# A change to a kernel

A Trainium2 kernel in Tile for eight cores. Each change is traced through the code before it is run; then its result is given, and at the end why.

## The inputs

From the reference program:

~~~python
D_MODEL = 1024
BATCH = 1
SEQ = 2048
DEPTH = 1
CHUNK = 64
POOL_WIDTH = D_MODEL // 2
POOL_WINDOWS = (2, 4, 8, 16)
N_POOL_GROUPS = len(POOL_WINDOWS)
POOL_GROUP = POOL_WIDTH // N_POOL_GROUPS
SB_WIDTH = D_MODEL - POOL_WIDTH
SB_HEAD_DIM = 64
SB_HEADS = SB_WIDTH // SB_HEAD_DIM
Q_BLOCK = 128
D_FF = 4 * D_MODEL
PLE_DIM = 256
IN_WIDTH = POOL_WIDTH + 3 * SB_WIDTH
EPS = 1e-6
kernel_name = "hybrid_pool_stickbreaking_block"
_drawn_inputs = setup_float32
def setup_float32(seed: int = 0) -> dict:
    key = jax.random.key(0)
    ks = jax.random.split(key, 20)
    f32 = jnp.float32
    def nrm(k, shape, fan_in):
        return jax.random.normal(k, shape, f32) * (fan_in ** -0.5)
    def gain(k, shape):
        return 1.0 + 0.05 * jax.random.normal(k, shape, f32)
    return {
        "x": jax.random.normal(ks[0], (BATCH, SEQ, D_MODEL), f32),
        "p": jax.random.normal(ks[1], (DEPTH, BATCH, SEQ, PLE_DIM), f32),
        "g_mix_pre": gain(ks[2], (DEPTH, D_MODEL)),
        "w_in": nrm(ks[3], (DEPTH, D_MODEL, IN_WIDTH), D_MODEL),
        "w_pool": nrm(ks[4], (DEPTH, N_POOL_GROUPS, POOL_GROUP, POOL_GROUP), POOL_GROUP),
        "pool_scale": gain(ks[5], (DEPTH, POOL_WIDTH)),
        "g_sb": gain(ks[6], (DEPTH, SB_WIDTH)),
        "w_out": nrm(ks[7], (DEPTH, D_MODEL, D_MODEL), D_MODEL),
        "g_mix_post": gain(ks[8], (DEPTH, D_MODEL)),
        "g_mlp_pre": gain(ks[9], (DEPTH, D_MODEL)),
        "w_up": nrm(ks[10], (DEPTH, D_MODEL, D_FF), D_MODEL),
        "w_down": nrm(ks[11], (DEPTH, D_FF, D_MODEL), D_FF),
        "g_mlp_post": gain(ks[12], (DEPTH, D_MODEL)),
        "w_ple_gate": nrm(ks[13], (DEPTH, D_MODEL, D_MODEL), D_MODEL),
        "w_ple_proj": nrm(ks[14], (DEPTH, PLE_DIM, D_MODEL), PLE_DIM),
        "g_ple": gain(ks[15], (DEPTH, D_MODEL)),
    }
def setup_float32(seed=0):
    import zlib
    import numpy as np
    out = dict(_drawn_inputs(seed))
    spreads = {}
    factors = {}
    for name, (base, spread) in spreads.items():
        noise = np.random.default_rng([zlib.crc32(name.encode()), seed]).standard_normal(out[name].shape)
        drawn = base * np.exp(spread * noise) if base else spread * noise
        out[name] = __import__('jax').numpy.asarray(drawn.astype(out[name].dtype))
    for name, factor in factors.items():
        out[name] = (out[name] * factor).astype(out[name].dtype)
    return out
def setup_inputs():
    return {k: jnp.asarray(v).astype(jnp.bfloat16) for k, v in setup_float32(0).items()}
~~~

## The kernel

This version passes the check below. Lines that stand in the diff are not repeated here, as marked.

~~~python
import numpy as np
import ml_dtypes
import concourse.bass as bass
from concourse import mybir
BF = mybir.dt.bfloat16
F32 = mybir.dt.float32
AF = mybir.ActivationFunctionType
ALU = mybir.AluOpType
GROUPS = [list(range(8))]
EPS = 1e-6
WINDOWS = (2, 4, 8, 16)
def input_shard_spec():
    return {}
def _tables():
    stat = np.zeros((128, 256), np.float32)
    stat[:, :128] = np.eye(128)
    t = np.arange(128)
    stat[:, 128:] = np.where(t[None, :] < t[:, None], 0.0, -30000.0)
    per = np.zeros((8, 128, 68), np.float32)
    for r in range(8):
        for g, w in enumerate(WINDOWS):
            cnt = np.minimum(128 * r + np.arange(16) + 1, w)
            per[r, :, g * 16:(g + 1) * 16] = (1.0 / cnt)[None, :]
        per[r, :, 64] = 1.0
        if r == 0:
            per[r, :16, 64] = 0.0
    return stat.astype(ml_dtypes.bfloat16), per
def kernel(tc, ins, outs):
    nc = tc.nc
    x, p, out = ins["x"], ins["p"], outs[0]
    stat_np, per_np = _tables()
    stat_d = nc.inline_tensor(stat_np, name="stat_tab")
    per_d = nc.inline_tensor(per_np, name="per_tab")
# ... lines 34 to 51 stand in the diff
        dmask = stat[:, 128:256]
        grow = cst.tile([24, 128], BF, name="grow")
        nc.scalar.dma_start(out=grow[0:8, :], in_=ins["g_mix_pre"][0].rearrange("(k p) -> k p", p=128))
        nc.scalar.dma_start(out=grow[8:16, :], in_=ins["g_mlp_pre"][0].rearrange("(k p) -> k p", p=128))
# ... lines 56 to 83 stand in the diff
        nc.gpsimd.memset(zero[:], 0.0)
# ... lines 85 to 143 stand in the diff
            cc.wait_inc(sem, i1 + i2, acquire=[rqk[T][:], rv[T][:]])
# ... lines 145 to 313 stand in the diff
~~~

## The check

Each version is built for the chip and then run in the instruction-level simulator with its race detector on. The run must end, and the outputs must be finite and agree with the reference within bounds. A version can fail by a data race, a semaphore race, a deadlock, NaN or inf, wrong values, a read of memory that it has not written, or a refusal by the build. The simulator fills memory that was never written with NaN and refuses most reads of bytes that still belong to an earlier tile. Tile gives a tile its slot at its first write; tiles of one tag take their slots in the order in which the code first writes them, while other ready work may be reordered; a deadlock over slots is found when the kernel is built.

## Change 1, to the kernel above

~~~diff
--- before.py
+++ after.py
@@ -34,18 +34,19 @@
     pid = nc.sync.partition_id()
     from contextlib import ExitStack
     with ExitStack() as st:
-        def pool(name, bufs=1):
-            return st.enter_context(tc.sbuf_pool(name=name, bufs=bufs))
-        cst = pool("cst")
+        cst = st.enter_context(tc.sbuf_pool(name="cst", bufs=1))
+        wk = st.enter_context(tc.sbuf_pool(name="wk", bufs=1))
+        big = st.enter_context(tc.sbuf_pool(name="big", bufs=1))
         ps = st.enter_context(tc.psum_pool(name="ps", bufs=1))
-        ring = pool("ring", 6)
-        wk = pool("wk")
+        SLOT = 8192
+        def place(slot, shape, dt, name, byte=0, bufs=1):
+            return big.tile(shape, dt, name=name, tag=name, bufs=bufs, offset=slot * SLOT + byte)
+        def psum(shape, dt, tag):
+            bufs = {"z": 2, "tr": 1, "o": 1, "acc": 1, "mm": 2}[tag]
+            return ps.tile(shape, dt, name=tag, tag=tag, bufs=bufs)
         xt = [cst.tile([128, 1024], BF, name=f"x{T}") for T in range(2)]
-        xh = wk.tile([32, 1024], BF, name="xh")
+        xh = place(4, [32, 1024], BF, "xh", 6144)
         nc.sync.dma_start(out=xt[0][:], in_=x[0, bass.ds(pid * 128, 128), :])
-        nc.sync.dma_start(out=xt[1][:], in_=x[0, bass.ds(pid * 128 + 1024, 128), :])
-        nc.sync.dma_start(out=xh[0:16, :], in_=x[0, bass.ds((pid * 128 + 2032) % 2048, 16), :])
-        nc.sync.dma_start(out=xh[16:32, :], in_=x[0, bass.ds(pid * 128 + 1008, 16), :])
         stat = cst.tile([128, 256], BF, name="stat")
         nc.scalar.dma_start(out=stat[:], in_=stat_d[:, :])
         ident = stat[:, 0:128]
@@ -56,28 +57,50 @@
         nc.scalar.dma_start(out=grow[16:20, :], in_=ins["g_sb"][0].rearrange("(k p) -> k p", p=128))
         nc.scalar.dma_start(out=grow[20:24, :], in_=ins["pool_scale"][0].rearrange("(k p) -> k p", p=128))
         w_in = ins["w_in"][0].rearrange("(k p) n -> p k n", p=128)
-        def wtile():
-            return ring.tile([128, 8, 512], BF, name="w", tag="w")
+        w_up = ins["w_up"][0].rearrange("(k p) n -> p k n", p=128)
+        w_dn = ins["w_down"][0].rearrange("(f j p) n -> f p j n", p=128, j=4)
+        w_gt = ins["w_ple_gate"][0].rearrange("(k p) n -> p k n", p=128)
         win = []
-        for lo in (512, 1024, 1536, 0):
-            w = wtile()
+        def load_win(lo, slot):
+            w = place(slot, [128, 8, 512], BF, f"win{slot}")
             nc.sync.dma_start(out=w[:], in_=w_in[:, :, lo:lo + 512])
             win.append(w)
+        load_win(512, 0)
+        nc.sync.dma_start(out=xt[1][:], in_=x[0, bass.ds(pid * 128 + 1024, 128), :])
+        load_win(1024, 1)
+        nc.sync.dma_start(out=xh[0:16, :], in_=x[0, bass.ds((pid * 128 + 2032) % 2048, 16), :])
+        nc.sync.dma_start(out=xh[16:32, :], in_=x[0, bass.ds(pid * 128 + 1008, 16), :])
         per = cst.tile([128, 68], F32, name="per")
         nc.sync.dma_start(out=per[:], in_=per_d[bass.ds(pid, 1), :, :].rearrange("o p c -> (o p) c"))
-        gbc = {}
-        for n in ("g_mix_post", "g_mlp_post", "g_ple"):
-            gbc[n] = cst.tile([128, 1024], BF, name=n)
-            nc.scalar.dma_start(out=gbc[n][:], in_=ins[n][0:1, :].partition_broadcast(128).rearrange("p o c -> p (o c)") if False else ins[n][0, :].partition_broadcast(128))
+        load_win(1536, 2)
+        load_win(0, 3)
         wpool = cst.tile([128, 4, 128], BF, name="wpool")
-        nc.scalar.dma_start(out=wpool[:], in_=ins["w_pool"][0].rearrange("g c d -> c g d"))
-        pt = [wk.tile([128, 256], BF, name=f"pt{T}") for T in range(2)]
+        nc.sync.dma_start(out=wpool[:], in_=ins["w_pool"][0].rearrange("g c d -> c g d"))
+        pt = [place(4, [128, 256], BF, f"pt{T}", 4608 + 512 * T) for T in range(2)]
         for T in range(2):
             nc.sync.dma_start(out=pt[T][:], in_=p[0, 0, bass.ds(pid * 128 + 1024 * T, 128), :])
-        wple = cst.tile([128, 2, 1024], BF, name="wple")
+        wple = place(6, [128, 2, 1024], BF, "wple")
         nc.sync.dma_start(out=wple[:], in_=ins["w_ple_proj"][0].rearrange("(k p) n -> p k n", p=128))
-        wout = cst.tile([128, 8, 1024], BF, name="wout")
+        gbc = {}
+        gbc["g_ple"] = place(6, [128, 1024], BF, "gple", 4096)
+        for n in ("g_mix_post", "g_mlp_post"):
+            gbc[n] = cst.tile([128, 1024], BF, name=n)
+        for n in ("g_ple", "g_mix_post", "g_mlp_post"):
+            nc.sync.dma_start(out=gbc[n][:], in_=ins[n][0, :].partition_broadcast(128))
+        wout = place(8, [128, 8, 1024], BF, "wout")
         nc.sync.dma_start(out=wout[:], in_=ins["w_out"][0].rearrange("(k p) n -> p k n", p=128))
+        def load_up(fc, slot, nm="u"):
+            w = place(slot, [128, 8, 512], BF, f"{nm}{fc}")
+            nc.sync.dma_start(out=w[:], in_=w_up[:, :, fc * 512:(fc + 1) * 512])
+            return w
+        def load_dn(fc, slot, nm="d"):
+            w = place(slot, [128, 4, 1024], BF, f"{nm}{fc}")
+            nc.sync.dma_start(out=w[:], in_=w_dn[fc])
+            return w
+        def load_gt(n, slot):
+            w = place(slot, [128, 8, 512], BF, f"gt{n}")
+            nc.sync.dma_start(out=w[:], in_=w_gt[:, :, n * 512:(n + 1) * 512])
+            return w
         mh = cst.tile([128, 8], F32, name="mh")
         nc.gpsimd.memset(mh[:], -0.5)
         zero = cst.tile([128, 1], F32, name="zero")
@@ -85,59 +108,54 @@
         rqk = [cst.tile([128, 8, 2, 128], BF, name=f"rqk{T}") for T in range(2)]
         rv = [cst.tile([128, 8, 64], BF, name=f"rv{T}") for T in range(2)]
         ro = [cst.tile([128, 8, 64], BF, name=f"ro{T}") for T in range(2)]
-        gat = [[cst.tile([128, 8, 512], BF, name=f"gat{T}{n}") for n in range(2)] for T in range(1)]
-        gat.append(gat[0])
         for T in range(2):
             nc.gpsimd.memset(rqk[T][64:128, :, :, :], 0.0)
-        def rms(src, n, scale, width=1):
-            P = src.shape[0]
-            junk = wk.tile([128, 1024], BF, name="junk", tag="junk", bufs=2)
-            ms = wk.tile([128, 1], F32, name="ms", tag="ms", bufs=4)
-            nc.scalar.activation(junk[0:P, 0:n], src, AF.Square, scale=scale, accum_out=ms[0:P, :])
-            rs = wk.tile([128, 1], F32, name="rs", tag="rs", bufs=4)
-            nc.gpsimd.tensor_scalar(out=rs[0:P, :], in0=ms[0:P, :], scalar1=EPS, scalar2=None, op0=ALU.add)
-            nc.gpsimd.tensor_tensor(out=rs[0:P, :], in0=rs[0:P, :], in1=mh[0:P, 0:1], op=ALU.pow)
-            return rs[0:P, :]
-        def psum(shape, dt, tag):
-            bufs = {"z": 2, "tr": 1, "o": 1, "acc": 1, "mm": 2}[tag]
-            return ps.tile(shape, dt, name=tag, tag=tag, bufs=bufs)
-        gp = psum([128, 24], BF, "tr")
-        nc.tensor.transpose(gp[:], grow[:], ident[0:24, 0:24])
+        def rsq(ms, w=1, scale2=None):
+            rs = wk.tile([128, 8], F32, name="rs", tag="rs", bufs=6)[0:ms.shape[0], 0:w]
+            nc.gpsimd.tensor_scalar(out=rs, in0=ms, scalar1=EPS, scalar2=None, op0=ALU.add)
+            nc.gpsimd.tensor_tensor(out=rs, in0=rs, in1=mh[0:ms.shape[0], 0:w], op=ALU.pow)
+            return rs
+        def square(src, n, scale, ms):
+            junk = wk.tile([128, 1024], BF, name="junk", tag="junk", bufs=1)
+            nc.scalar.activation(junk[0:src.shape[0], 0:n], src, AF.Square, scale=scale, accum_out=ms)
+        def msq():
+            return wk.tile([128, 2], F32, name="ms", tag="ms", bufs=6)
+        hnT = place(4, [128, 8, 288], BF, "hnT")
+        mqk = [place(5, [64, 8, 2, 128], BF, f"mqk{T}", 4096 * T) for T in range(2)]
+        mv = [place(6, [128, 8, 64], BF, f"mv{T}", 6144 + 1024 * T) for T in range(2)]
         gT = cst.tile([128, 24], F32, name="gT")
-        nc.vector.tensor_copy(gT[:], gp[:])
-        hnT = wk.tile([128, 8, 288], BF, name="hnT")
-        def norm_T(src, P, dst, gcol, mask=None):
-            rs = rms(src, 1024, 1.0 / 32)
+        def norm(src, P, mask=None):
+            ms = msq()
+            square(src, 1024, 1.0 / 32, ms[0:P, 0:1])
+            rs = rsq(ms[0:P, 0:1])
             if mask is not None:
                 nc.vector.tensor_mul(rs, rs, mask)
             hn = wk.tile([128, 1024], BF, name="hn", tag="hn", bufs=2)
             nc.vector.tensor_scalar(out=hn[0:P, :], in0=src, scalar1=rs, scalar2=None, op0=ALU.mult)
+            return hn
+        def norm_T(hn, P, dst):
             tp = psum([128, 8, 128], BF, "tr")
             for k in range(8):
                 nc.tensor.transpose(tp[:, k, 0:P], hn[0:P, k * 128:(k + 1) * 128], ident[0:P, 0:P])
-            if isinstance(dst, list):
-                for (lo, n, d) in dst:
-                    nc.vector.tensor_tensor(out=d, in0=tp[:, :, lo:lo + n], in1=gT[:, gcol:gcol + 8].unsqueeze(2).to_broadcast([128, 8, n]), op=ALU.mult)
-            else:
-                nc.vector.tensor_tensor(out=dst, in0=tp[:, :, 0:P], in1=gT[:, gcol:gcol + 8].unsqueeze(2).to_broadcast([128, 8, P]), op=ALU.mult)
+            for (lo, n, d) in dst:
+                nc.vector.tensor_tensor(out=d, in0=tp[:, :, lo:lo + n], in1=gT[:, 0:8].unsqueeze(2).to_broadcast([128, 8, n]), op=ALU.mult)
         colA = (16, 160)
-        mqk = [wk.tile([64, 8, 2, 128], BF, name=f"mqk{T}") for T in range(2)]
-        mv = [wk.tile([128, 8, 64], BF, name=f"mv{T}") for T in range(2)]
-        def qkv(T):
+        def qk(T, c):
             c0 = colA[T]
-            for c in range(2):
-                q4 = psum([128, 4, 128], F32, "mm")
-                for h in range(4):
-                    for k in range(8):
-                        nc.tensor.matmul(q4[:, h, :], lhsT=win[c][:, k, h * 128:(h + 1) * 128], rhs=hnT[:, k, c0:c0 + 128], start=(k == 0), stop=(k == 7))
-                mv_ = mqk[T][:, :, c, :].rearrange("p (j g) t -> p g j t", g=2)
-                nc.vector.tensor_copy(mv_[:, 0], q4[0:64])
-                nc.scalar.copy(mv_[:, 1], q4[64:128])
+            q4 = psum([128, 4, 128], F32, "mm")
+            for h in range(4):
+                for k in range(8):
+                    nc.tensor.matmul(q4[:, h, :], lhsT=win[c][:, k, h * 128:(h + 1) * 128], rhs=hnT[:, k, c0:c0 + 128], start=(k == 0), stop=(k == 7))
+            mv_ = mqk[T][:, :, c, :].rearrange("p (j g) t -> p g j t", g=2)
+            nc.vector.tensor_copy(mv_[:, 0], q4[0:64])
+            nc.scalar.copy(mv_[:, 1], q4[64:128])
+        def vproj(T):
+            c0 = colA[T]
             v = psum([128, 512], F32, "mm")
             for k in range(8):
                 nc.tensor.matmul(v[:], lhsT=hnT[:, k, c0:c0 + 128], rhs=win[2][:, k, :], start=(k == 0), stop=(k == 7))
             nc.vector.tensor_copy(mv[T][:], v[:].rearrange("p (h c) -> p h c", h=8))
-        om = [wk.tile([128, 8, 64], BF, name=f"om{T}") for T in range(2)]
+        om = [cst.tile([128, 8, 64], BF, name=f"om{T}") for T in range(2)]
         def send_qkv(cc, T, sem):
             i1 = cc.remote_dma_broadcast_einops(rqk[T][0:64].rearrange("p s c t -> p s (c t)"), mqk[T][:].rearrange("p s c t -> p s (c t)"), remote_sem=sem, rearrange="R p S f -> S p R f")
             i2 = cc.remote_dma_broadcast_einops(rv[T][:], mv[T][:], remote_sem=sem, rearrange="R p S f -> S p R f")
@@ -145,169 +163,329 @@
         def send_o(cc, T, sem):
             i2 = cc.remote_dma_broadcast_einops(ro[T][:], om[T][:], remote_sem=sem, rearrange="R p S f -> S p R f")
             cc.wait_inc(sem, i2, acquire=[ro[T][:]])
-        def send_out(cc, T, n, om_, sem):
-            i2 = cc.remote_dma_broadcast_einops(gat[T][n][:], om_[:], remote_sem=sem, repeat="R p f -> S p R f")
-            cc.wait_inc(sem, i2, acquire=[gat[T][n][:]])
-        def attend(T, r):
-            nkeys = 1024 * T + 128 * (r + 1)
-            R = wk.tile([128, 2049], F32, name="R", tag="R", bufs=2)
-            nc.gpsimd.memset(R[:, nkeys:nkeys + 1], 1.0)
-            pieces = [(T, r + 1)] + ([(0, 8)] if T else [])
-            o = psum([128, 64], F32, "o")
-            first = True
-            for pi, (Tk, nb) in enumerate(pieces):
-                base = 1024 * Tk
-                diag = pi == 0
-                for c0 in reversed(range(0, nb, 4)):
-                    c1 = min(c0 + 4, nb)
+        class Piece:
+            pass
+        def attention(after):
+            pieces = []
+            for T in range(2):
+                for r in range(8):
+                    blk = Piece()
+                    blk.R = blk.o = None
+                    lst = [(T, r + 1)] + ([(0, 8)] if T else [])
+                    for pi, (Tk, nb) in enumerate(lst):
+                        q = Piece()
+                        q.blk, q.T, q.r, q.Tk, q.nb = blk, T, r, Tk, nb
+                        q.first, q.last = pi == 0, pi == len(lst) - 1
+                        pieces.append(q)
+            osm = [wk.tile([128, 8, 64], F32, name=f"os{T}", tag="os", bufs=1) for T in range(1)] * 2
+            mso = [cst.tile([128, 8], F32, name=f"mso{T}") for T in range(2)]
+            def Z(q):
+                blk = q.blk
+                nkeys = 1024 * q.T + 128 * (q.r + 1)
+                if q.first:
+                    blk.R = wk.tile([128, 2049], F32, name="R", tag="R", bufs=2)
+                    nc.gpsimd.memset(blk.R[:, nkeys:nkeys + 1], 1.0)
+                R, base, n = blk.R, 1024 * q.Tk, q.nb * 128
+                for c0 in reversed(range(0, q.nb, 4)):
+                    c1 = min(c0 + 4, q.nb)
                     z = psum([128, 512], F32, "z")
-                    n = (c1 - c0) * 128
-                    has = diag and c1 == nb
-                    nc.tensor.matmul(z[:, 0:n], lhsT=rqk[T][:, r, 0, :], rhs=rqk[Tk][:, c0:c1, 1, :], start=True, stop=not has)
+                    w = (c1 - c0) * 128
+                    has = q.first and c1 == q.nb
+                    nc.tensor.matmul(z[:, 0:w], lhsT=rqk[q.T][:, q.r, 0, :], rhs=rqk[q.Tk][:, c0:c1, 1, :], start=True, stop=not has)
                     if has:
-                        nc.tensor.matmul(z[:, n - 128:n], lhsT=ident, rhs=dmask, start=False, stop=True)
-                    nc.scalar.activation(R[:, base + c0 * 128:base + c0 * 128 + n], z[:, 0:n], AF.Sigmoid, scale=-0.125)
-                n = nb * 128
+                        nc.tensor.matmul(z[:, w - 128:w], lhsT=ident, rhs=dmask, start=False, stop=True)
+                    nc.scalar.activation(R[:, base + c0 * 128:base + c0 * 128 + w], z[:, 0:w], AF.Sigmoid, scale=-0.125)
                 rv_ = R[:, base:base + n][:, ::-1]
-                nc.vector.tensor_tensor_scan(out=rv_, data0=rv_, data1=zero[:].to_broadcast([128, n]), initial=R[:, base + n:base + n + 1] if not diag else 1.0, op0=ALU.mult, op1=ALU.add)
-                a = wk.tile([128, 1024], BF, name="a", tag="a", bufs=2)
-                nc.gpsimd.tensor_tensor(out=a[:, 0:n], in0=R[:, base + 1:base + n + 1], in1=R[:, base:base + n], op=ALU.subtract)
+                nc.vector.tensor_tensor_scan(out=rv_, data0=rv_, data1=zero[:].to_broadcast([128, n]), initial=1.0 if q.first else R[:, base + n:base + n + 1], op0=ALU.mult, op1=ALU.add)
+                q.a = wk.tile([128, 1024], BF, name="a", tag="a", bufs=2)
+                nc.gpsimd.tensor_tensor(out=q.a[:, 0:n], in0=R[:, base + 1:base + n + 1], in1=R[:, base:base + n], op=ALU.subtract)
+            def TR(q):
                 tp = psum([128, 8, 128], BF, "tr")
-                for j in range(nb):
-                    nc.tensor.transpose(tp[:, j, :], a[:, j * 128:(j + 1) * 128], ident)
-                aT = wk.tile([128, 8, 128], BF, name="aT", tag="aT", bufs=2)
-                nc.scalar.copy(aT[:, 0:nb, :], tp[:, 0:nb, :])
-                for j in range(nb):
-                    last = pi == len(pieces) - 1 and j == nb - 1
-                    nc.tensor.matmul(o[:], lhsT=aT[:, j, :], rhs=rv[Tk][:, j, :], start=first, stop=last)
-                    first = False
-            os_ = wk.tile([128, 64], F32, name="os", tag="os", bufs=2)
-            nc.vector.tensor_copy(os_[:], o[:])
-            rs = rms(os_[:], 64, 0.125)
-            nc.vector.tensor_scalar(out=om[T][:, r, :], in0=os_[:], scalar1=rs, scalar2=None, op0=ALU.mult)
+                for j in range(q.nb):
+                    nc.tensor.transpose(tp[:, j, :], q.a[:, j * 128:(j + 1) * 128], ident)
+                q.aT = wk.tile([128, 8, 128], BF, name="aT", tag="aT", bufs=2)
+                nc.scalar.copy(q.aT[:, 0:q.nb, :], tp[:, 0:q.nb, :])
+            def AV(q):
+                blk, T, r = q.blk, q.T, q.r
+                if q.first:
+                    blk.o = psum([128, 64], F32, "o")
+                for j in range(q.nb):
+                    nc.tensor.matmul(blk.o[:], lhsT=q.aT[:, j, :], rhs=rv[q.Tk][:, j, :], start=q.first and j == 0, stop=q.last and j == q.nb - 1)
+                if q.last:
+                    os_ = osm[T]
+                    nc.vector.tensor_copy(os_[:, r, :], blk.o[:])
+                    square(os_[:, r, :], 64, 0.125, mso[T][:, r:r + 1])
+                    ends = {3: 0, 7: 4} if T == 0 else {3: 0, 6: 4, 7: 7}
+                    if r in ends:
+                        lo = ends[r]
+                        rs = rsq(mso[T][:, lo:r + 1], r + 1 - lo)
+                        nc.vector.tensor_tensor(out=om[T][:, lo:r + 1, :], in0=os_[:, lo:r + 1, :], in1=rs.unsqueeze(2).to_broadcast([128, r + 1 - lo, 64]), op=ALU.mult)
+                    if r == 7:
+                        after(T)
+            steps, nA = [], None
+            N = len(pieces)
+            steps.append((pieces[0].nb * 128, lambda: Z(pieces[0])))
+            steps.append((pieces[1].nb * 128, lambda: Z(pieces[1])))
+            for i in range(N + 1):
+                if i + 2 < N:
+                    steps.append((pieces[i + 2].nb * 128, lambda i=i: Z(pieces[i + 2])))
+                if i < N:
+                    steps.append((pieces[i].nb * 128, lambda i=i: TR(pieces[i])))
+                if i >= 1:
+                    steps.append((pieces[i - 1].nb * 64, lambda i=i: AV(pieces[i - 1])))
+                    if pieces[i - 1].T == 0 and pieces[i - 1].r == 7:
+                        nA = len(steps)
+            return steps, nA
         ypT = cst.tile([128, 4, 256], BF, name="ypT")
-        def pool_mix():
-            uT = wk.tile([128, 4, 288], F32, name="uT")
-            for g in range(4):
-                u = psum([128, 288], F32, "mm")
-                for k in range(8):
-                    nc.tensor.matmul(u[:], lhsT=win[3][:, k, g * 128:(g + 1) * 128], rhs=hnT[:, k, :], start=(k == 0), stop=(k == 7))
-                nc.scalar.copy(uT[:, g, :], u[:])
-            for g in range(4):
-                w = WINDOWS[g]
-                cur = uT[:, g, :].rearrange("p (b t) -> p b t", b=2)
-                s = 1
-                while s < w:
-                    nxt = wk.tile([128, 2, 144], F32, name="win", tag="win", bufs=2)
-                    lo = 2 * s - 1
-                    nc.gpsimd.tensor_tensor(out=nxt[:, :, lo:144], in0=cur[:, :, lo:144], in1=cur[:, :, lo - s:144 - s], op=ALU.add)
-                    cur = nxt
-                    s *= 2
-                d = wk.tile([128, 2, 128], BF, name="d", tag="d", bufs=2)
-                uv = uT[:, g, :].rearrange("p (b t) -> p b t", b=2)
-                nc.vector.scalar_tensor_tensor(out=d[:], in0=cur[:, :, 16:144], scalar=1.0 / w, in1=uv[:, :, 16:144], op0=ALU.mult, op1=ALU.subtract)
-                f = wk.tile([128, 16], F32, name="f16", tag="f16", bufs=2)
-                nc.vector.tensor_mul(f[:], cur[:, 0, 16:32], per[:, g * 16:(g + 1) * 16])
-                nc.vector.tensor_sub(d[:, 0, 0:16], f[:], uv[:, 0, 16:32])
-                y = psum([128, 256], F32, "mm")
-                nc.tensor.matmul(y[:], lhsT=wpool[:, g, :], rhs=d[:].rearrange("p b t -> p (b t)"), start=True, stop=True)
-                nc.vector.tensor_scalar(out=ypT[:, g, :], in0=y[:], scalar1=gT[:, 20 + g:21 + g], scalar2=None, op0=ALU.mult)
+        uT = place(7, [128, 4, 288], F32, "uT")
+        def u_proj(g):
+            u = psum([128, 288], F32, "mm")
+            for k in range(8):
+                nc.tensor.matmul(u[:], lhsT=win[3][:, k, g * 128:(g + 1) * 128], rhs=hnT[:, k, :], start=(k == 0), stop=(k == 7))
+            nc.scalar.copy(uT[:, g, :], u[:])
+        dd = {}
+        def pool_win(g):
+            w = WINDOWS[g]
+            cur = uT[:, g, :].rearrange("p (b t) -> p b t", b=2)
+            s = 1
+            while s < w:
+                nxt = place(7, [128, 2, 144], F32, "win", 4608, bufs=2)
+                lo = 2 * s - 1
+                nc.gpsimd.tensor_tensor(out=nxt[:, :, lo:144], in0=cur[:, :, lo:144], in1=cur[:, :, lo - s:144 - s], op=ALU.add)
+                cur = nxt
+                s *= 2
+            d = place(7, [128, 2, 128], BF, "dpool", 6912, bufs=2)
+            uv = uT[:, g, :].rearrange("p (b t) -> p b t", b=2)
+            nc.vector.scalar_tensor_tensor(out=d[:], in0=cur[:, :, 16:144], scalar=1.0 / w, in1=uv[:, :, 16:144], op0=ALU.mult, op1=ALU.subtract)
+            f = wk.tile([128, 16], F32, name="f16", tag="f16", bufs=2)
+            nc.vector.tensor_mul(f[:], cur[:, 0, 16:32], per[:, g * 16:(g + 1) * 16])
+            nc.vector.tensor_sub(d[:, 0, 0:16], f[:], uv[:, 0, 16:32])
+            dd[g] = d
+        def pool_mm(g):
+            y = psum([128, 256], F32, "mm")
+            nc.tensor.matmul(y[:], lhsT=wpool[:, g, :], rhs=dd[g][:].rearrange("p b t -> p (b t)"), start=True, stop=True)
+            nc.vector.tensor_scalar(out=ypT[:, g, :], in0=y[:], scalar1=gT[:, 20 + g:21 + g], scalar2=None, op0=ALU.mult)
         e = [cst.tile([128, 1024], BF, name=f"e{T}") for T in range(2)]
-        def ple(T):
+        pTs = {}
+        def ple_T(T):
             tp = psum([128, 2, 128], BF, "tr")
             for k in range(2):
                 nc.tensor.transpose(tp[:, k, :], pt[T][:, k * 128:(k + 1) * 128], ident)
-            pT = wk.tile([128, 2, 128], BF, name="pT", tag="pT")
+            pT = wk.tile([128, 2, 128], BF, name="pT", tag="pT", bufs=2)
             nc.vector.tensor_copy(pT[:], tp[:])
+            pTs[T] = pT
+        def ple_mm(T):
             pe = psum([128, 1024], F32, "acc")
+            ms = msq()
             for n in range(2):
                 for k in range(2):
-                    nc.tensor.matmul(pe[:, n * 512:(n + 1) * 512], lhsT=pT[:, k, :], rhs=wple[:, k, n * 512:(n + 1) * 512], start=(k == 0), stop=(k == 1))
-            rs = rms(pe[:], 1024, 1.0 / 32)
+                    nc.tensor.matmul(pe[:, n * 512:(n + 1) * 512], lhsT=pTs[T][:, k, :], rhs=wple[:, k, n * 512:(n + 1) * 512], start=(k == 0), stop=(k == 1))
+            square(pe[:], 1024, 1.0 / 32, ms[:, 0:1])
+            rs = rsq(ms[:, 0:1])
             nc.vector.scalar_tensor_tensor(out=e[T][:], in0=pe[:], scalar=rs, in1=gbc["g_ple"][:], op0=ALU.mult, op1=ALU.mult)
-        w_up = ins["w_up"][0].rearrange("(k p) n -> p k n", p=128)
-        w_dn = ins["w_down"][0].rearrange("(f j p) n -> f p j n", p=128, j=4)
-        w_gt = ins["w_ple_gate"][0].rearrange("(k p) n -> p k n", p=128)
         ht = [cst.tile([128, 1024], F32, name=f"h{T}") for T in range(2)]
-        def resid(T, acc, g, base):
-            rs = rms(acc[:], 1024, 1.0 / 32)
-            tmp = wk.tile([128, 1024], F32, name="tmp", tag="tmp")
-            nc.vector.scalar_tensor_tensor(out=tmp[:], in0=acc[:], scalar=rs, in1=gbc[g][:], op0=ALU.mult, op1=ALU.mult)
-            nc.vector.tensor_add(ht[T][:], tmp[:], base)
-        def mix(T):
-            tp = psum([128, 4, 128], BF, "tr")
-            rof = ro[T][:].rearrange("p h c -> p (h c)")
-            for k in range(4):
-                nc.tensor.transpose(tp[:, k, :], rof[:, k * 128:(k + 1) * 128], ident)
-            ysT = wk.tile([128, 4, 128], BF, name="ysT", tag="ysT")
-            nc.vector.tensor_tensor(out=ysT[:], in0=tp[:], in1=gT[:, 16:20].unsqueeze(2).to_broadcast([128, 4, 128]), op=ALU.mult)
-            acc = psum([128, 1024], F32, "acc")
+        srs = [cst.tile([128, 1], F32, name=f"srs{T}") for T in range(2)]
+        state = [Piece(), Piece()]
+        H = (slice(0, 512), slice(512, 1024))
+        def resid(T, acc, ms, g, base, s=None):
+            m1 = wk.tile([128, 1], F32, name="m1", tag="m1", bufs=4)
+            nc.vector.tensor_add(m1[:], ms[:, 0:1], ms[:, 1:2])
+            if s is not None:
+                nc.vector.tensor_scalar(out=m1[:], in0=m1[:], scalar1=s, scalar2=s, op0=ALU.mult, op1=ALU.mult)
+            rs = rsq(m1[:])
+            if s is not None:
+                rs2 = wk.tile([128, 1], F32, name="m1", tag="m1", bufs=4)
+                nc.vector.tensor_mul(rs2[:], rs, s)
+                rs = rs2[:]
+            hb = wk.tile([128, 1024], BF, name="hn", tag="hn", bufs=2)
             for n in range(2):
+                tmp = wk.tile([128, 512], F32, name="tmp", tag="tmp", bufs=2)
+                nc.vector.scalar_tensor_tensor(out=tmp[:], in0=acc[:, H[n]], scalar=rs, in1=gbc[g][:, H[n]], op0=ALU.mult, op1=ALU.mult)
+                nc.vector.tensor_add(ht[T][:, H[n]], tmp[:], base[:, H[n]])
+                nc.scalar.copy(hb[:, H[n]], ht[T][:, H[n]])
+            return hb
+        def tpose(T, gcol=None):
+            hb = state[T].hb
+            hT = wk.tile([128, 8, 128], BF, name="h2T", tag="h2T", bufs=2)
+            tp = psum([128, 8, 128], BF, "tr")
+            for n in range(2):
+                for k in range(4 * n, 4 * n + 4):
+                    nc.tensor.transpose(tp[:, k, :], hb[:, k * 128:(k + 1) * 128], ident)
+                ks = slice(4 * n, 4 * n + 4)
+                if gcol is None:
+                    nc.scalar.copy(hT[:, ks, :], tp[:, ks, :])
+                else:
+                    nc.vector.tensor_tensor(out=hT[:, ks, :], in0=tp[:, ks, :], in1=gT[:, gcol + 4 * n:gcol + 4 * n + 4].unsqueeze(2).to_broadcast([128, 4, 128]), op=ALU.mult)
+            state[T].hT = hT
+        def mix_steps(T):
+            s = state[T]
+            def ys():
+                tp = psum([128, 4, 128], BF, "tr")
+                rof = ro[T][:].rearrange("p h c -> p (h c)")
+                for k in range(4):
+                    nc.tensor.transpose(tp[:, k, :], rof[:, k * 128:(k + 1) * 128], ident)
+                s.ysT = wk.tile([128, 4, 128], BF, name="ysT", tag="ysT")
+                nc.vector.tensor_tensor(out=s.ysT[:], in0=tp[:], in1=gT[:, 16:20].unsqueeze(2).to_broadcast([128, 4, 128]), op=ALU.mult)
+            def half(n):
+                if n == 0:
+                    s.acc = psum([128, 1024], F32, "acc")
+                    s.ms = msq()
                 for k in range(8):
-                    l = ypT[:, k, T * 128:(T + 1) * 128] if k < 4 else ysT[:, k - 4, :]
-                    nc.tensor.matmul(acc[:, n * 512:(n + 1) * 512], lhsT=l, rhs=wout[:, k, n * 512:(n + 1) * 512], start=(k == 0), stop=(k == 7))
-            resid(T, acc, "g_mix_post", xt[T][:])
-        def mlp(T):
-            h2T = wk.tile([128, 8, 128], BF, name="h2T", tag="h2T", bufs=2)
-            norm_T(ht[T][:], 128, h2T[:], 8)
-            acc = psum([128, 1024], F32, "acc")
-            for fc in range(8):
-                wu = wtile()
-                nc.sync.dma_start(out=wu[:], in_=w_up[:, :, fc * 512:(fc + 1) * 512])
-                m = psum([128, 4, 128], F32, "mm")
-                for j in range(4):
+                    l = ypT[:, k, T * 128:(T + 1) * 128] if k < 4 else s.ysT[:, k - 4, :]
+                    nc.tensor.matmul(s.acc[:, H[n]], lhsT=l, rhs=wout[:, k, H[n]], start=(k == 0), stop=(k == 7))
+                square(s.acc[:, H[n]], 512, 1.0 / 32, s.ms[:, n:n + 1])
+                if n == 1:
+                    s.hb = resid(T, s.acc, s.ms, "g_mix_post", xt[T])
+                    ms = msq()
+                    square(ht[T][:], 1024, 1.0 / 32, ms[:, 0:1])
+                    nc.gpsimd.tensor_scalar(out=srs[T][:], in0=ms[:, 0:1], scalar1=EPS, scalar2=None, op0=ALU.add)
+                    nc.gpsimd.tensor_tensor(out=srs[T][:], in0=srs[T][:], in1=mh[:, 1:2], op=ALU.pow)
+            return [(512, ys), (4096, lambda: half(0)), (4096, lambda: half(1))]
+        def mlp_steps(T, order, weights):
+            s = state[T]
+            steps = [(1024, lambda: tpose(T, 8))]
+            ms_, ts_ = {}, {}
+            def up(i, half):
+                fc = order[i]
+                wu = weights[fc][0]
+                if half == 0:
+                    ms_[i] = psum([128, 4, 128], F32, "mm")
+                m = ms_[i]
+                for j in (0, 1) if half == 0 else (2, 3):
                     for k in range(8):
-                        nc.tensor.matmul(m[:, j, :], lhsT=wu[:, k, j * 128:(j + 1) * 128], rhs=h2T[:, k, :], start=(k == 0), stop=(k == 7))
-                r_ = wk.tile([128, 4, 128], BF, name="relu", tag="relu", bufs=2)
-                nc.scalar.activation(r_[:], m[:], AF.Relu)
-                mT = wk.tile([128, 4, 128], BF, name="mT", tag="mT", bufs=3)
-                nc.vector.tensor_mul(mT[:], r_[:], r_[:])
-                wd = wtile()
-                nc.sync.dma_start(out=wd[:].rearrange("p k n -> p (k n)").rearrange("p (j n) -> p j n", j=4), in_=w_dn[fc])
-                wdv = wd[:].rearrange("p k n -> p (k n)").rearrange("p (j n) -> p j n", j=4)
-                for j in range(4):
-                    for n in range(2):
-                        nc.tensor.matmul(acc[:, n * 512:(n + 1) * 512], lhsT=mT[:, j, :], rhs=wdv[:, j, n * 512:(n + 1) * 512], start=(fc == 0 and j == 0), stop=(fc == 7 and j == 3))
-            resid(T, acc, "g_mlp_post", ht[T][:])
-        def gate(cc, T, sems):
-            hb = wk.tile([128, 1024], BF, name="hn", tag="hn", bufs=2)
-            nc.scalar.copy(hb[:], ht[T][:])
-            tp = psum([128, 8, 128], BF, "tr")
-            for k in range(8):
-                nc.tensor.transpose(tp[:, k, :], hb[:, k * 128:(k + 1) * 128], ident)
-            h3T = wk.tile([128, 8, 128], BF, name="h2T", tag="h2T", bufs=2)
-            nc.vector.tensor_copy(h3T[:], tp[:])
-            for n in range(2):
-                wg = wtile()
-                nc.sync.dma_start(out=wg[:], in_=w_gt[:, :, n * 512:(n + 1) * 512])
+                        nc.tensor.matmul(m[:, j, :], lhsT=wu[:, k, j * 128:(j + 1) * 128], rhs=s.hT[:, k, :], start=(k == 0), stop=(k == 7))
+                if half == 1:
+                    r_ = wk.tile([128, 4, 128], BF, name="relu", tag="relu", bufs=2)
+                    nc.scalar.activation(r_[:], m[:], AF.Relu)
+                    ts_[i] = wk.tile([128, 4, 128], BF, name="mT", tag="mT", bufs=3)
+                    nc.vector.tensor_mul(ts_[i][:], r_[:], r_[:])
+            def down(i, half):
+                fc = order[i]
+                wd = weights[fc][1]
+                last = i == len(order) - 1
+                if i == 0 and half == 0:
+                    s.acc = psum([128, 1024], F32, "acc")
+                    s.ms = msq()
+                pairs = [(j, half) for j in range(4)] if last else [(j, n) for j in (2 * half, 2 * half + 1) for n in range(2)]
+                for j, n in pairs:
+                    nc.tensor.matmul(s.acc[:, H[n]], lhsT=ts_[i][:, j, :], rhs=wd[:, j, H[n]], start=(i == 0 and j == 0), stop=(last and j == 3))
+                if last:
+                    square(s.acc[:, H[half]], 512, 1.0 / 32, s.ms[:, half:half + 1])
+                    if half == 1:
+                        s.hb = resid(T, s.acc, s.ms, "g_mlp_post", ht[T], s=srs[T][:])
+            n = len(order)
+            for i in range(n + 1):
+                for half in range(2):
+                    if i < n:
+                        steps.append((2048, lambda i=i, half=half: up(i, half)))
+                for half in range(2):
+                    if i >= 1:
+                        steps.append((2048, lambda i=i, half=half: down(i - 1, half)))
+            return steps
+        ob = [[cst.tile([128, 512], BF, name=f"ob{T}{n}") for n in range(2)] for T in range(2)]
+        def gate_steps(T, wg, after):
+            s = state[T]
+            def g_(n):
                 g = psum([128, 512], F32, "mm")
                 for k in range(8):
-                    nc.tensor.matmul(g[:], lhsT=h3T[:, k, :], rhs=wg[:, k, :], start=(k == 0), stop=(k == 7))
+                    nc.tensor.matmul(g[:], lhsT=s.hT[:, k, :], rhs=wg[n][:, k, :], start=(k == 0), stop=(k == 7))
                 gs = wk.tile([128, 512], BF, name="gs", tag="gs", bufs=2)
                 nc.scalar.activation(gs[:], g[:], AF.Sigmoid)
-                sl = slice(n * 512, (n + 1) * 512)
-                nc.vector.tensor_mul(gs[:], gs[:], e[T][:, sl])
-                ob = wk.tile([128, 512], BF, name="ob", tag="ob", bufs=2)
-                nc.vector.tensor_add(ob[:], gs[:], ht[T][:, sl])
-                send_out(cc, T, n, ob, sems[n])
-                nc.sync.dma_start(out=out[0, T * 1024:(T + 1) * 1024, sl].rearrange("(r p) c -> p r c", p=128), in_=gat[T][n][:])
-        norm_T(xt[0][:], 128, hnT[:, :, 16:144], 0)
-        norm_T(xt[1][:], 128, hnT[:, :, 160:288], 0)
-        norm_T(xh[:], 32, [(0, 16, hnT[:, :, 0:16]), (16, 16, hnT[:, :, 144:160])], 0, mask=per[0:32, 64:65])
+                nc.vector.tensor_mul(gs[:], gs[:], e[T][:, H[n]])
+                nc.vector.tensor_add(ob[T][n][:], gs[:], ht[T][:, H[n]])
+                after(n)
+            return [(1024, lambda: tpose(T)), (4096, lambda: g_(0)), (4096, lambda: g_(1))]
+        def merge(*tracks):
+            items = []
+            for ti, (steps, lo, hi) in enumerate(tracks):
+                tot = sum(c for c, _ in steps) or 1
+                acc = 0
+                for i, (c, f) in enumerate(steps):
+                    items.append((lo + (hi - lo) * acc / tot, ti, i, f))
+                    acc += c
+            items.sort(key=lambda t: t[:3])
+            for it in items:
+                it[3]()
+        PEO = {mybir.EngineType.PE}
+        st.enter_context(tc.manual_schedule(engines=PEO))
+        gp = psum([128, 24], BF, "tr")
+        nc.tensor.transpose(gp[:], grow[:], ident[0:24, 0:24])
+        nc.vector.tensor_copy(gT[:], gp[:])
+        hnA = norm(xt[0][:], 128)
+        norm_T(hnA, 128, [(0, 128, hnT[:, :, 16:144])])
         with tc.collective(replica_groups=GROUPS, sems=2, shared_outs=[rqk[0][:], rqk[1][:], rv[0][:], rv[1][:]]) as cc:
-            for T in range(2):
-                qkv(T)
-                send_qkv(cc, T, cc.sems[T])
-        pool_mix()
-        for T in range(2):
-            ple(T)
+            hnB = norm(xt[1][:], 128)
+            qk(0, 0)
+            norm_T(hnB, 128, [(0, 128, hnT[:, :, 160:288])])
+            qk(0, 1)
+            vproj(0)
+            send_qkv(cc, 0, cc.sems[0])
+            hnH = norm(xh[:], 32, mask=per[0:32, 64:65])
+            qk(1, 0)
+            norm_T(hnH, 32, [(0, 16, hnT[:, :, 0:16]), (16, 16, hnT[:, :, 144:160])])
+            qk(1, 1)
+            vproj(1)
+            send_qkv(cc, 1, cc.sems[1])
+        W = {}
+        W[0] = (load_up(0, 10), load_dn(0, 11))
+        W[1] = (load_up(1, 12), load_dn(1, 13))
         with tc.collective(replica_groups=GROUPS, sems=2, shared_outs=[ro[0][:], ro[1][:]]) as cc:
-            for T in range(2):
-                for r in range(8):
-                    attend(T, r)
-                send_o(cc, T, cc.sems[T])
-        for T in range(2):
-            mix(T)
-            mlp(T)
-            with tc.collective(replica_groups=GROUPS, sems=2, shared_outs=[gat[T][0][:], gat[T][1][:]]) as cc:
-                gate(cc, T, cc.sems)
+            ple_T(0)
+            ple_T(1)
+            for g in range(4):
+                u_proj(g)
+            for g in range(4):
+                pool_win(g)
+            ple_mm(0)
+            W[2] = (load_up(2, 0), load_dn(2, 1))
+            steps, nA = attention(lambda T: send_o(cc, T, cc.sems[T]))
+            fill = [(256, lambda g=g: pool_mm(g)) for g in range(4)] + [(2048, lambda: ple_mm(1))]
+            merge((steps[:nA], 0, 1), (fill, 0.05, 0.6))
+            W[3] = (load_up(3, 2), load_dn(3, 3))
+            W[4] = (load_up(4, 4), load_dn(4, 5))
+            W[5] = (load_up(5, 6), load_dn(5, 7))
+            pend = {}
+            def late(k):
+                if k == "u6":
+                    W[6] = (load_up(6, 10), load_dn(6, 11))
+                elif k == "u7":
+                    W[7] = (load_up(7, 12), load_dn(7, 13))
+                elif k == "g":
+                    pend["g"] = [load_gt(0, 0), load_gt(1, 1)]
+            m_ = mlp_steps(0, list(range(8)), W)
+            m_.insert(1 + 2 + 4, (0, lambda: late("u6")))
+            m_.insert(1 + 2 + 4 + 1 + 4, (0, lambda: late("u7")))
+            m_.insert(1 + 2 + 4 + 1 + 4 + 1 + 4, (0, lambda: late("g")))
+            tailA = mix_steps(0)
+            merge((steps[nA:], 0, 1), (tailA, 0.17, 0.27), (m_, 0.37, 1.12))
+        wg = pend["g"]
+        gA = gate_steps(0, wg, lambda n: None)
+        gA[0][1]()
+        for c, f in mix_steps(1):
+            f()
+        gA[1][1]()
+        WB = dict(W)
+        WB[0] = (load_up(0, 8, "ru"), load_dn(0, 9, "rd"))
+        mB = mlp_steps(1, [7, 6, 5, 4, 3, 0, 1, 2], WB)
+        cut = 1 + 2 + 4
+        for c, f in mB[:cut]:
+            f()
+        WB[1] = (load_up(1, 12, "ru"), load_dn(1, 13, "rd"))
+        for c, f in mB[cut:cut + 4]:
+            f()
+        WB[2] = (load_up(2, 10, "ru"), load_dn(2, 11, "rd"))
+        for c, f in mB[cut + 4:cut + 16]:
+            f()
+        gat = [[place(4, [128, 8, 512], BF, "gatA0"), place(5, [128, 8, 512], BF, "gatA1")], [place(6, [128, 8, 512], BF, "gatB0"), place(7, [128, 8, 512], BF, "gatB1")]]
+        def send_out(cc, T, n, sem):
+            i2 = cc.remote_dma_broadcast_einops(gat[T][n][:], ob[T][n][:], remote_sem=sem, repeat="R p f -> S p R f")
+            cc.wait_inc(sem, i2, acquire=[gat[T][n][:]])
+            nc.sync.dma_start(out=out[0, T * 1024:(T + 1) * 1024, H[n]].rearrange("(r p) c -> p r c", p=128), in_=gat[T][n][:])
+        with tc.collective(replica_groups=GROUPS, sems=4, shared_outs=[gat[T][n][:] for T in range(2) for n in range(2)]) as cc:
+            for n in range(2):
+                send_out(cc, 0, n, cc.sems[n])
+            for c, f in mB[cut + 16:]:
+                f()
+            gA[2][1]()
+            for c, f in gate_steps(1, wg, lambda n: send_out(cc, 1, n, cc.sems[2 + n])):
+                f()
~~~

### Trace

1. The diff in order.
   - Pools: `ring` goes. `big` holds tiles at fixed byte offsets (`slot * 8192 + byte`), and `psum` moves up.
   - Loads: `win0..3` go to slots 0-3, `xh`/`pt`/`hnT` to 4, `mqk` to 5, `wple`/`gple`/`mv` to 6, `uT`/`win`/`dpool` to 7, `wout` to 8-9. MLP weights reuse slots 0-13.
   - Norms: `rms` becomes `square`, `msq` and `rsq`.
   - Attention: split into Z, TR and AV steps. Tags are `R` 2, `a` 2, `aT` 2, `os` 1.
   - Pooling and PLE: split into steps. `dpool` has two buffers.
   - Mix, MLP, gate: step lists. The MLP norm is deferred through `srs`. `ob` becomes four `cst` tiles.
   - Driver: a manual PE order, `merge`, late loads, `gat` in slots 4-7, and one final collective with four semaphores.

2. Does SBUF fit?
   - `big`: 14 × 8192 = 114688 bytes.
   - `wk`: R 16448, junk 2048, hn/a/aT 12288, os 2048, tmp 4096, h2T 4096, ysT 1024, relu 2048, mT 3072, gs 2048, pT 1024, small about 640. The sum is 50880.
   - `cst`: xt 4096, stat 512, grow 256, per 288, wpool 1024, two gains 4096, mh and zero 64, rqk 8192, rv/ro/om 6144, gT 96, mso 64, ypT 2048, e 4096, ht 8192, srs 64, ob 4096. The sum is 43328.
   - The total is 208896, against about 208 KiB = 212992 usable, which is what the Trainium skill's SBUF page leaves on trn2. It fits by about 4 KiB.

3. Does PSUM fit? z 2 + tr 1 + o 1 + acc 2 (one tile of 4096 bytes) + mm 2 = 8 banks. That is exactly the eight available.

4. Can attention starve for slots under the fixed PE order? The order is Z(i+2), TR(i), AV(i-1). The `a` of piece i+2 needs the buffer of piece i, which TR(i) frees. Only the GpSimd subtract waits for it, while TR(i) follows on PE without needing that subtract. For T = 0, R of piece i+2 needs the subtract of piece i, whose `a` was freed by TR(i-2), already issued. `aT` of piece i needs AV(i-2), also earlier. No cycle appears.

5. `pool_win(0..3)` precedes all `pool_mm`, with two `dpool` buffers. d of group 2 waits for `pool_mm(0)`, which reads only d of group 0 and sits early in `fill`. Group 3's `win` tiles stall behind it, but attention's GpSimd work does not depend on them and may be scheduled meanwhile. The stall resolves.

6. Weight slots in MLP A. `late("u6")` sits at index 7, after tpose, up0 twice, up1 twice and down0 twice, so slots 10-11 (u0, d0) are finished. Index 12 follows down1, so 12-13 are finished. Index 17 follows down2, so 0-1 are finished before `gt0` and `gt1`. In MLP B the order is 7,6,5,4,3,0,1,2. Slots 12-13 are reloaded after down of 7, 10-11 after down of 6, and 8-9 after both `wout` halves. `gat` in 4-7 comes after downs of 5, 4 and 3. How the builder orders overlapping offsets of different tags is not visible in the printed lines.

7. Is the deferred norm right? `srs` is 1/rms(h), so ReLU squared leaves a true output s²·acc. `resid` uses acc·s·(s²·ms+EPS)^-0.5, while the reference scale is s²·(s⁴·ms+EPS)^-0.5. Both reduce to ms^-0.5 when EPS is small, so only EPS weighting differs. The two halves of `ms` are added before use, and each was scaled by 1/32. Values hold here.

8. PSUM flags in `down`. Start is set at i == 0, j == 0 for each half, and the halves are separate banks. The first matmul therefore clears only its own 2 KiB bank, as the Trainium skill's PSUM page states. The last piece runs j = 0..3 for one half, stops it, then squares that half. This closes.

9. Who writes `ob[T][n]` before each send? `gate_steps` returns `[tpose, g_(0), g_(1)]`, each a pair (cost, function). The only writer of `ob[T][n]` is `nc.vector.tensor_add(ob[T][n][:], gs[:], ht[T][:, H[n]])` inside `g_(n)`.
   - `gA[0][1]()` runs tpose for T = 0.
   - `gA[1][1]()` runs `g_(0)` and writes `ob[0][0]`.
   - `gA[2][1]()` would run `g_(1)` and write `ob[0][1]`.

   For A, `after` is `lambda n: None`, so the sends are made elsewhere.

10. Those sends are `for n in range(2): send_out(cc, 0, n, cc.sems[n])`, at the top of the last collective. Trip n = 0 reads `ob[0][0]`, already written. Trip n = 1 reads `ob[0][1][:]` as the source of `remote_dma_broadcast_einops`. Only after the loop come `mB[cut + 16:]` and then `gA[2][1]()`. Could an earlier write fill these bytes? `ob` is four separate `cst` tiles of distinct names, none shared or memset, and `g_(1)` is called once for A. The read therefore precedes every write in code order.

11. Could scheduling reverse it? Tile derives dependencies from traced accesses. With the read traced first, the later `tensor_add` becomes a write after a read and must follow the send. No schedule makes the send see the gate's second half. The tile also has no slot yet, since a slot comes at the first write. On every core the send reads data never written.

12. The other sends: T = 1 passes `lambda n: send_out(cc, 1, n, ...)`, called right after the add for `ob[1][n]`, so those are ordered. `send_o` follows the `om` writes at r == 7, and the ranges 0-3, 4-6, 7 cover T = 1.

13. Weighing. The certain fault is the broadcast of `ob[0][1]` ahead of its only writer. Overlapping offsets remain a lesser uncertainty. The forecast is a read of memory that was never written, whether the builder or the simulator reports it. A slot deadlock at build time, because the reader has no slot and the writer waits for the reader, is second.

Verdict before the run: it reads memory that it has not written, or goes out of bounds (chance of passing: 4 in 100).

### Result

The version read memory that it had not written, or went out of bounds.

~~~text
concourse.bass_interp.WorkerFailure: Worker process crashed during simulation: 4 (exit code 1), 5 (exit code 1)
Worker 4 raised RuntimeError: Attempt to read data for sbuf tensor ob01_177 (id: 49) accessed memory that's uninitialized
(The other workers' errors are in this exception's `raised`, and on stderr.)
~~~

## Trying a fix

Steps 9 to 11 of the trace already found this fault. The tensor `ob01_177` in the message of worker 4 is `ob[0][1]`, and its only writer is `gA[2][1]()`. The send of n = 1 has to be traced after that call.

~~~diff
--- before.py
+++ after.py
@@ -483,9 +483,9 @@
             nc.sync.dma_start(out=out[0, T * 1024:(T + 1) * 1024, H[n]].rearrange("(r p) c -> p r c", p=128), in_=gat[T][n][:])
         with tc.collective(replica_groups=GROUPS, sems=4, shared_outs=[gat[T][n][:] for T in range(2) for n in range(2)]) as cc:
-            for n in range(2):
-                send_out(cc, 0, n, cc.sems[n])
+            send_out(cc, 0, 0, cc.sems[0])
             for c, f in mB[cut + 16:]:
                 f()
             gA[2][1]()
+            send_out(cc, 0, 1, cc.sems[1])
             for c, f in gate_steps(1, wg, lambda n: send_out(cc, 1, n, cc.sems[2 + n])):
                 f()
~~~

The broadcast of `ob[0][1]` now follows its `tensor_add`, so it depends on a finished write. The order on the tensor engine, the tiles and the four semaphores stay the same, with one send on each. `gatA1` is filled later, as `gatB0` and `gatB1` already are. The remaining risk is a second fault hidden by the first, in the overlapping slots or the remote counts, since no run has yet gone past this read. A pass is likely. Chance of passing: 80 in 100.

The patched version passed the check.

The run confirms that sending half 1 after its add removes the uninitialized read. It does not test a chip, on which the patched version was not run. The patch cures the fault and adds only the order that the data needs. The four semaphores, the late `gA[2][1]()` and the early send of half 0 all remain. The printed lines show no other send ahead of its writer.

## Why change 1 failed

The deciding rule comes from the code and the result: a tile's writer must be traced before its reader, or the dependency becomes a write after a read and fixes the wrong order.

In the kernel before change 1, `gate` called `send_out` directly after its `tensor_add`, with a fresh `ob` for each n. Change 1 removed that adjacency for T = 0.

A chip would be harmed: by the code, old SBUF bytes would be pushed into `gat[0][1]` and stored as columns 512 to 1023 of the first 1024 rows. Not run on a chip.

The trace in hindsight. The forecast was right, and by the real cause. Steps 9 to 11 decided it. Step 5 has a slip, which changes nothing: the first of group 3's four `win` tiles takes the buffer of group 2's second, which is already free, so only the later three stall.

The result settles the doubt in step 13: the build did not refuse or deadlock, and the simulator reported the read. Step 6 left open how overlapping offsets of different tags are ordered. Tile keeps their first writes in program order, each waiting for the last use of the tiles written earlier on its bytes, and the patched version keeps those offsets and passes. It also keeps the pooling order of step 5, whose claim that attention's GpSimd work "may be scheduled meanwhile" rested on the scheduler.

To carry over. When a function that computed and sent a tile is split into steps called from elsewhere, check for each index that the step writing the tile is called before the send that reads it.
